# A change to a kernel

A Trainium2 kernel in Tile. Each change is traced through the code before it is run; then its result is given, and at the end why.

## The inputs

From the reference program:

~~~python
D_MODEL = 1024
BATCH = 1
SEQ = 1024
DEPTH = 1
CTX_LEN = 256
GRID_W = 64
D_SSM = D_MODEL
SSM_HEADDIM = 64
SSM_HEADS = D_SSM // SSM_HEADDIM
SSM_GROUPS = 2
D_STATE = 128
D_CONV = 5
CHUNK = 128
D_POOL = D_MODEL
POOL_WINDOWS = (2, 4, 8, 16)
POOL_GROUP = D_POOL // len(POOL_WINDOWS)
D_MIX = D_SSM + D_POOL
D_XBC = D_SSM + 2 * SSM_GROUPS * D_STATE
D_IN_PROJ = D_SSM + D_XBC + 2 * SSM_HEADS + D_POOL
D_FF = 4 * D_MODEL
EPS = 1e-6
IN_SPLITS = (D_SSM, D_SSM + D_XBC, D_SSM + D_XBC + 2 * SSM_HEADS)
kernel_name = "hybrid_ssd_pool_dit_block"
_first_inputs = setup_inputs
_narrow_inputs = setup_inputs
~~~

The reference program's inputs, by name, type and shape:

~~~text
x: float32 [1, 1024, 1024]
c: float32 [1, 1024]
ctx: float32 [1, 256, 1024]
c_ctx: float32 [1024]
w_ada: float32 [1, 1024, 6144]
b_ada: float32 [1, 6144]
pre_mix_g: float32 [1, 1024]
post_mix_g: float32 [1, 1024]
pre_mlp_g: float32 [1, 1024]
post_mlp_g: float32 [1, 1024]
w_in: float32 [1, 1024, 3616]
conv_w: float32 [1, 5, 1536]
conv_b: float32 [1, 1536]
dt_bias: float32 [1, 2, 16]
a_log: float32 [1, 2, 16]
d_skip: float32 [1, 16]
ssm_norm_w: float32 [1, 1024]
pool_w: float32 [1, 4, 256, 256]
pool_scale: float32 [1, 1024]
w_out: float32 [1, 2048, 1024]
w_mlp1: float32 [1, 1024, 4096]
w_mlp2: float32 [1, 4096, 1024]
~~~

## The kernel

This version passes the check below. Parts that the changes do not touch are left out, as marked.

~~~python
from contextlib import ExitStack
import numpy as np
import concourse.bass as bass
import concourse.tile as tile
from concourse import mybir
F32 = mybir.dt.float32
F32R = mybir.dt.float32r
AF = mybir.ActivationFunctionType
ALU = mybir.AluOpType
PSUM = bass.MemoryType.PSUM
DRAM = bass.MemoryType.DRAM
P = 128
KT = 8
T = 1024
TB = 512
TC = 256
NB = T // TB
NCL = T // P
NCC = TC // P
H = 16
GW = 64
GR = T // GW
EPS = 1e-6
WINDOWS = (2, 4, 8, 16)
_VEC = {}
_NV = 0
for _name, _n in (
    ("cc", 16), ("b_ada", 48), ("pre_mix_g", 8), ("post_mix_g", 8), ("pre_mlp_g", 8),
    ("post_mlp_g", 8), ("conv_w", 60), ("conv_b", 12), ("ssm_w", 8), ("pool_s", 8), ("d_skip", 8),
):
    _VEC[_name] = (_NV, _NV + _n)
    _NV += _n
_MATS = ("ident", "U", "L", "SU", "SL", "ones", "c1024", "c512", "sel")
PX, PB, PC, PZ, PU = 0, 8, 10, 12, 20
# ... lines 35 to 43 stand in the diff
    psy = ctx.enter_context(tc.tile_pool(name="psy", bufs=1, space=PSUM))
    psm = ctx.enter_context(tc.tile_pool(name="psm", bufs=2, space=PSUM))
    poolA = ctx.enter_context(tc.tile_pool(name="poolA", bufs=4))
    wp = ctx.enter_context(tc.tile_pool(name="wp", bufs=2))
    def dense_ps(name):
        return psd.tile([P, TB], F32, tag="d", name=name)
    def pair_ps(name):
        return psm.tile([P, 2, TB], F32, tag="m", name=name)
    def misc_ps(name):
# ... lines 53 to 62 stand in the diff
    sy.dma_start(mats, A["mats"])
    M = {n: mats[:, i, :] for i, n in enumerate(_MATS)}
# ... lines 65 to 73 stand in the diff
        tt(lo[:, :k], raw[:, :k], hi[:, :k].bitcast(F32), ALU.subtract)
        return hi, lo
    W = A["w_in"]
    order = [W[PB], W[PB + 1]] + [W[PX + m] for m in range(8)]
# ... lines 78 to 86 stand in the diff
    for q in range(4):
        if q:
# ... lines 89 to 103 stand in the diff
        fetch(i + 2)
        return loaded[i]
    def mm3(out, w, rhs, k0=0, kn=KT, rk0=0, start=True, stop=True, cols=None):
        whi, wlo = w
        rhi, rlo = rhs
        c = slice(None) if cols is None else cols
        for k in range(kn):
            a, b = whi[:, k0 + k, :], wlo[:, k0 + k, :]
            r, s = rhi[:, rk0 + k, c], rlo[:, rk0 + k, c]
            pe.matmul(out, a, r, start=start and k == 0, stop=False)
            pe.matmul(out, a, s, start=False, stop=False)
            pe.matmul(out, b, r, start=False, stop=stop and k == kn - 1)
    def split(src, hi, lo):
# ... lines 117 to 145 stand in the diff
            tt(q, r, r, ALU.mult)
            stt(q, q, -0.5, v, ALU.mult, ALU.mult)
            stt(r, q, 1.5, r, ALU.add, ALU.mult)
# ... lines 149 to 162 stand in the diff
    hctx = new_pool(esR, "hctx", 1, side="right")
    hc_hi = hctx.tile([P, KT, TC], F32R, name="hc_hi")
    hc_lo = hctx.tile([P, KT, TC], F32R, name="hc_lo")
# ... lines 166 to 172 stand in the diff
    for j in range(4):
        for hf in range(2):
# ... lines 175 to 180 stand in the diff
        sy.dma_start(x_t, A["xT"][b])
        xb.append(x_t)
    wdt = const.tile([P, KT, 32], F32, name="wdt")
# ... lines 184 to 202 stand in the diff
                      start=True, stop=True)
        for half in range(2):
            tt(
                ada1[:, half * 8 + 2 * j : half * 8 + 2 * j + 2, :],
                pt[:, 4 * half : 4 * half + 4].rearrange("p (a b) -> p a b", b=2),
                V("b_ada", half * 8 + 2 * j, 2).unsqueeze(2).broadcast_to([P, 2, 2]),
                ALU.add,
            )
        stt(
            G1[:, 2 * j : 2 * j + 2, :],
            ada1[:, 8 + 2 * j : 8 + 2 * j + 2, :],
            1.0,
            V("pre_mix_g", 2 * j, 2).unsqueeze(2).broadcast_to([P, 2, 2]),
            ALU.add,
            ALU.mult,
# ... lines 218 to 233 stand in the diff
                          h_lo[b][:, k, :], st0)
                if k % 2:
                    yield
    def step(g, n=1):
        for _ in range(n):
            next(g, None)
    esS = ctx.enter_context(ExitStack())
    ssd = new_pool(esS, "ssd", 1)
    w_l = ssd.tile([P, 2, NCL, H], F32, name="w_l")
    et_l = ssd.tile([P, NCL, 2, H], F32, name="et_l")
    LH = ssd.tile([P, KT, 2, P], F32R, name="LH")
    RH = [ssd.tile([P, TB], F32R, name=f"RH{i}") for i in range(2)]
# ... lines 246 to 254 stand in the diff
    rows_d = dram.tile([H, 2, NCL, P], F32, name="rows_d")
# ... lines 256 to 261 stand in the diff
        ps = dense_ps("dt_ps")
        for k in range(KT):
            g = k % 4
            o = ps[32 * g : 32 * g + 32, :n]
            pe.matmul(o, wdt[:, k, :], hl[0][:, k, :].bitcast(F32), start=k < 4, stop=False)
        for k in range(KT):
            g = k % 4
            o = ps[32 * g : 32 * g + 32, :n]
            pe.matmul(o, wdt[:, k, :], hl[1][:, k, :].bitcast(F32), start=False, stop=k >= 4)
        act(out, ps[:, :n], AF.Copy)
    def dt_chain(raws, nch, w_o, et_o, lat, pool):
# ... lines 273 to 279 left out
        for c0 in range(0, nch, 4):
            nc_ = min(4, nch - c0)
            pt = misc_ps("dtT")
            for c in range(nc_):
                pe.transpose(pt[:, c * P : (c + 1) * P], raws[:, (c0 + c) * P : (c0 + c + 1) * P], M["ident"])
            pv = pt[:, : nc_ * P].rearrange("p (c g d h) -> p d g c h", g=4, d=2, h=H)
            for d in range(2):
                o = v[:, d, c0 : c0 + nc_]
                tt(o, pv[:, d, 0], dtb[:, d].unsqueeze(1).broadcast_to([P, nc_, H]), ALU.add)
                for g in range(1, 4):
                    tt(o, pv[:, d, g], o, ALU.add)
        e, s, q, p, dt = new("e"), new("s"), new("q"), new("p"), new("dt")
        act(fl(q), fl(v), AF.Abs)
        act(fl(e), fl(q), AF.Exp, scale=-1.0)
        yield
        ve.tensor_scalar(out=fl(s), in0=fl(e), scalar1=2.0, scalar2=None, op0=ALU.add)
        ve.reciprocal(out=fl(s), in_=fl(s))
        stt(fl(s), fl(e), 2.0, fl(s), ALU.mult, ALU.mult)
        stt(fl(q), fl(s), 0.25, fl(s), ALU.mult, ALU.mult)
        ve.tensor_scalar(out=fl(p), in0=fl(q), scalar1=1.0 / 17.0, scalar2=None, op0=ALU.mult)
# ... lines 300 to 306 left out
        if lat:
            ve.tensor_scalar(out=fl(e), in0=fl(dt), scalar1=1e-37, scalar2=None, op0=ALU.max)
            act(fl(q), fl(e), AF.Ln)
            pa = pair_ps("rows")
# ... lines 311 to 327 left out
            for hh in range(2):
                for d in range(2):
                    g = 2 * hh + d
                    for b in range(NB):
                        src = lh_d[hh::2, d, 4 * b : 4 * b + 4].rearrange("m c l t -> (c l) m t")
                        gp.dma_start(LH[32 * g + 2 : 32 * g + 18, :, b], src)
        pb = misc_ps("suf")
        pe.matmul(pb[:, 0:nn], M["SU"], dA[:, 0], start=True, stop=True)
        pe.matmul(pb[:, nn : 2 * nn], M["SL"], dA[:, 1], start=True, stop=True)
        pe.matmul(pb[:, 2 * nn : 4 * nn], M["ones"], fl(dA), start=True, stop=True)
        act(fl(w_o), pb[:, : 2 * nn], AF.Exp)
        if lat:
            pbt = pb[:, 2 * nn : 4 * nn].rearrange("p (d c h) -> p d c h", d=2, h=H)
            act(et_o[:, :, 0], pbt[:, 0], AF.Exp)
            for c in range(nch):
                act(et_o[:, c, 1], pbt[:, 1, nch - 1 - c], AF.Exp)
        else:
            act(fl(et_o), pb[:, 2 * nn : 4 * nn], AF.Exp)
        tt(fl(w_o), fl(w_o), fl(dt), ALU.mult)
    def conv_taps(pad, n, i, out, center=None):
        w0, _ = _VEC["conv_w"]
        def wc(j):
            return vec[:, w0 + i * 5 + j : w0 + i * 5 + j + 1]
        if center is None:
            ve.tensor_scalar(out=out, in0=pad[:, 2 : 2 + n], scalar1=wc(2), scalar2=V("conv_b", i, 1),
                             op0=ALU.mult, op1=ALU.add)
        for j in (0, 1, 3, 4):
            stt(out, pad[:, j : j + n], wc(j), out, ALU.mult, ALU.add)
    def conv_center(ps, i, out):
        w0, _ = _VEC["conv_w"]
        act(out, ps, AF.Identity, bias=V("conv_b", i, 1), scale=vec[:, w0 + i * 5 + 2 : w0 + i * 5 + 3])
    hc = (hc_hi, hc_lo)
    esC = ctx.enter_context(ExitStack())
    cp = new_pool(esC, "cp", 1)
    padc = cp.tile([P, 10, TC + 4], F32, name="padc")
    ve.memset(padc[:, :, 0:2], 0.0)
    ve.memset(padc[:, :, TC + 2 : TC + 4], 0.0)
    Bc = cp.tile([P, 2, NCC, P], F32, name="Bc")
    xn = x_norm()
    step(xn)
    for i in range(10):
        w = next_piece()
# ... lines 370 to 376 stand in the diff
        pass
    esR.close()
    ssb = new_pool(esS, "ssb", 1, side="right")
    Btok = ssb.tile([P, 2, NCL, P], F32, name="Btok")
    Cf = ssb.tile([P, 2, T], F32, name="Cf")
    CB = ssb.tile([P, 2, NCL, P], F32, name="CB")
    def ctx_work():
        ch = dt_chain(dtr_c, NCC, w_c, et_c, False, cp)
        step(ch)
        fs = {}
        def feat(i):
            f = cp.tile([P, TC], F32, tag="cfeat", name="cfeat", bufs=3)
            conv_taps(padc[:, i], TC, (8, 9, 0, 1, 2, 3, 4, 5, 6, 7)[i], f)
            act(f, f, AF.Silu)
            fs[i] = f
        def flip(i):
            f = fs.pop(i)
            pt = misc_ps("cT")
            for c in range(NCC):
                pe.transpose(pt[:, c * P : (c + 1) * P], f[:, c * P : (c + 1) * P], M["ident"])
            if i < 2:
                act(Bc[:, i].rearrange("p a b -> p (a b)"), pt[:, :TC], AF.Copy)
                return
            m = i - 2
            xt = cp.tile([P, TC], F32, tag="cxt", name="cxt", bufs=2)
            act(xt, pt[:, :TC], AF.Copy)
            xw = cp.tile([P, 2, NCC, P], F32, tag="cxw", name="cxw", bufs=3)
            for d in range(2):
                tt(
                    xw[:, d].rearrange("p c (h q) -> p c h q", h=2),
                    xt.rearrange("p (c h q) -> p c h q", c=NCC, h=2),
                    w_c[:, d, :, 2 * m : 2 * m + 2].unsqueeze(3).broadcast_to([P, NCC, 2, 64]),
                    ALU.mult,
# ... lines 410 to 444 left out
    def dense_blocks(w, evict, order_=(0, 1)):
        for b in order_:
            ps = dense_ps("dn")
            mm3(ps, w, hb[b])
            evict(b, ps)
# ... lines 450 to 467 left out
    for i in range(4):
# ... lines 469 to 471 left out
        def ev(b, ps):
            act(pad[:, 2 + b * TB : 2 + (b + 1) * TB], ps, AF.Copy)
            conv_center(ps, 8 + i, out[:, b * TB : (b + 1) * TB])
# ... lines 475 to 484 left out
    for _ in lat_dt:
        pass
    for _ in cw:
        pass
    def bc_group(g):
        for half in range(2):
            cs_ = slice(half * 4, half * 4 + 4)
            pt = misc_ps("BT")
            for c in range(4):
                cc = half * 4 + c
# ... lines 495 to 497 left out
            for c in range(4):
                cc = half * 4 + c
# ... lines 500 to 507 left out
    xp = new_pool(es1, "xp", 1)
# ... lines 509 to 512 left out
    def xs_tokens(m, f):
        xt = xp2.tile([P, NCL, P], F32, tag="xst", name="xst")
        xw = xp.tile([P, NCL, 2, P], F32, tag="xw", name="xw")
        pt = pair_ps("xT")
        for half in range(2):
            for c in range(4):
                cc = half * 4 + c
                pe.transpose(pt[:, half, c * P : (c + 1) * P], f[:, cc * P : (cc + 1) * P], M["ident"])
            cs_ = slice(half * 4, half * 4 + 4)
# ... lines 522 to 530 left out
    def xs_states(m, xw):
# ... lines 532 to 535 left out
        for j0 in (0, 4):
# ... lines 537 to 542 left out
            for j in js:
                prev_s = S0 if j == 0 else S[:, j - 1]
                tt(
                    S[:, j].rearrange("p d (h q) -> p d h q", h=2),
                    prev_s.rearrange("p d (h q) -> p d h q", h=2),
                    et_l[:, j, :, 2 * m : 2 * m + 2].unsqueeze(3).broadcast_to([P, 2, 2, 64]),
                    ALU.mult,
                )
                tt(S[:, j].rearrange("p d q -> p (d q)"), S[:, j].rearrange("p d q -> p (d q)"),
                   st[:, j - j0], ALU.add)
        return S0, S
    def state_in(S, d, cc):
        j = cc - 1 if d == 0 else NCL - 2 - cc
        return S[0][:, d] if j < 0 else S[1][:, j, d]
    def load_rows(m, b):
        rh = RH[(2 * m + b) % 2]
        bs = slice(4 * b, 4 * b + 4)
        for l in range(2):
            gp.dma_start(rh[l : P : 32, :], rh_d[2 * m : 2 * m + 2, :, l, bs, :].rearrange("h d c t -> (h d) (c t)"))
        E = xp2.tile([P, 2, TB], F32, tag="E", name="E")
        for hh in range(2):
            sy.dma_start(
                E[hh * 64 : (hh + 1) * 64].rearrange("p d (c t) -> p d c t", t=P),
                rows_d[2 * m + hh : 2 * m + hh + 1, :, bs, :].broadcast_to([64, 2, 4, P]),
            )
        return rh, E
    def decays(m, b, rh, D, hh):
        pa = pair_ps("arg")
        for d, mask in ((0, NSL), (1, NSU)):
# ... lines 572 to 578 stand in the diff
        for hh in range(2):
            tt(D[:, hh, 0], D[:, hh, 0],
               CB[:, g, 4 * b : 4 * b + 4].rearrange("p c t -> p (c t)"), ALU.mult)
    def off_out(m, b, S, E):
        g = m // 4
        po = pair_ps("off")
        for c in range(4):
            cc = b * 4 + c
            for d in range(2):
                pe.matmul(po[:, d, c * P : (c + 1) * P], state_in(S, d, cc), Cf[:, g, cc * P : (cc + 1) * P],
                          start=True, stop=True)
        tt(E, po, E, ALU.mult)
        tt(E[:, 0], E[:, 0], E[:, 1], ALU.add)
    def y_out(m, b, D, E, xt, xsf, zs):
        yp = psy.tile([P, TB], F32, tag="y", name="y")
        for c in range(4):
            cc = b * 4 + c
            for hh in range(2):
                sl = slice(hh * 64, hh * 64 + 64)
                pe.matmul(yp[sl, c * P : (c + 1) * P], xt[:, cc, sl], D[:, hh, 0, c * P : (c + 1) * P],
                          start=True, stop=True)
        bs = slice(b * TB, (b + 1) * TB)
        stt(xsf[:, bs], xsf[:, bs], V("d_skip", m, 1), yp, ALU.mult, ALU.add)
# ... lines 602 to 607 stand in the diff
        if pv is not None:
            pf, pzs, pxt, pS = pv
            rh0, E0 = load_rows(q, 0)
            rh1, E1 = load_rows(q, 1)
            D = xp.tile([P, 2, 2, TB], F32, tag="D", name="D")
            act(E0, E0, AF.Exp)
            decays(q, 0, rh0, D, 0)
        if m < 8:
            w = next_piece()
            f = xp2.tile([P, T], F32, tag="xsf", name="xsf")
            def ev(b, ps):
                act(pad[:, 2 + b * TB : 2 + (b + 1) * TB], ps, AF.Copy)
                conv_center(ps, m, f[:, b * TB : (b + 1) * TB])
            dense_blocks(w, ev, (0,))
        if pv is not None:
# ... lines 623 to 628 stand in the diff
        if pv is not None:
            y_out(q, 0, D, E0, pxt, pf, pzs)
            act(pzs[:, TB:], pzs[:, TB:], AF.Silu)
        if m < 8:
            act(f, f, AF.Silu)
            w = next_piece()
            zs = xp2.tile([P, T], F32, tag="zs", name="zs")
            dense_blocks(w, lambda b, ps: act(zs[:, :TB], ps, AF.Silu), (0,))
            xt, xw = xs_tokens(m, f)
        if pv is not None:
            D = xp.tile([P, 2, 2, TB], F32, tag="D", name="D")
            act(E1, E1, AF.Exp)
            decays(q, 1, rh1, D, 0)
            decays(q, 1, rh1, D, 1)
            off_out(q, 1, pS, E1)
            mats_y(q, 1, D)
        if m < 8:
            dense_blocks(w, lambda b, ps: act(zs[:, TB:], ps, AF.Copy), (1,))
        if pv is not None:
            y_out(q, 1, D, E1, pxt, pf, pzs)
        if m < 8:
            S = xs_states(m, xw)
# ... lines 651 to 822 stand in the diff
        ps = dense_ps("m1")
# ... lines 824 to 830 stand in the diff
                 poolB.tile([P, KT, TB], F32R, tag="B", name="hid_lo")) for b in range(NB)]
    hid = new_hid()
    n1 = mix_norm(1)
# ... lines 834 to 841 stand in the diff
        w = next_piece()
        mlp1(w, 1, m, hid, t3)
    esO.close()
    mlp = new_pool(ctx, "mlp", 1)
    acc = [mlp.tile([P, KT, TB], F32, name=f"acc{b}") for b in range(NB)]
    def accumulate(ps, b, m, cols, first):
        if first:
            act(acc[b][:, m, cols], ps, AF.Copy)
        else:
            tt(acc[b][:, m, cols], acc[b][:, m, cols], ps, ALU.add)
    full = slice(0, TB)
    for q in range(4):
        if q:
            hid = new_hid()
            for m in range(8):
                w = next_piece()
                for b in range(NB):
                    mlp1(w, b, m, hid, mlp)
        if q == 3:
            break
        for m in range(8):
            w = next_piece()
            for b in range(NB):
                ps = dense_ps("m2")
                mm3(ps, w, hid[b])
                accumulate(ps, b, m, full, q == 0)
    wq = []
    for half in range(2):
        wq.append((poolA.tile([P, 4, KT, P], F32R, tag="A", name="wq_hi"),
# ... lines 871 to 898 stand in the diff
    step(parts[0])
    step(parts[2])
    step(parts[1])
    step(parts[2])
def _pieces(w):
    k, n = w.shape
    return np.ascontiguousarray(w.reshape(k // P, P, n // P, P).transpose(2, 1, 0, 3))
def _cols(v):
    return np.ascontiguousarray(v.reshape(-1, P).T)
def _layout(x, c, ctx, c_ctx, w_ada, b_ada, pre_mix_g, post_mix_g, pre_mlp_g, post_mlp_g, w_in,
            conv_w, conv_b, dt_bias, a_log, d_skip, ssm_norm_w, pool_w, pool_scale, w_out, w_mlp1,
            w_mlp2):
    f = np.float32
    a = {}
    a["xT"] = np.ascontiguousarray(x[0].T.reshape(KT, P, NB, TB).transpose(2, 1, 0, 3))
    a["ctxT"] = np.ascontiguousarray(ctx[0].T.reshape(KT, P, TC).transpose(1, 0, 2))
    vec = [
        np.stack([_cols(c[0]), _cols(c_ctx)], axis=2).reshape(P, 16),
        _cols(b_ada[0]), _cols(pre_mix_g[0]), _cols(post_mix_g[0]), _cols(pre_mlp_g[0]),
        _cols(post_mlp_g[0]),
# ... lines 919 to 924 left out
    mats = {
        "ident": np.eye(P), "U": i[:, None] <= i[None, :], "L": i[:, None] >= i[None, :],
        "SU": i[:, None] > i[None, :], "SL": i[:, None] < i[None, :], "ones": np.ones((P, P)),
        "c1024": np.full((P, P), 1 / (32 * 1024)), "c512": np.full((P, P), 1 / (32 * 512)),
        "sel": (i[:, None] % 32) == i[None, :],
    }
    a["mats"] = np.stack([np.asarray(mats[n], f) for n in _MATS], axis=1)
# ... lines 932 to 946 left out
    for wd in WINDOWS:
# ... lines 948 to 972 left out
~~~

## The check

Each version is built for the chip and then run in the instruction-level simulator with its race detector on. The run must end, and the outputs must be finite and agree with the reference within bounds. A version can fail by a data race, a semaphore race, a deadlock, NaN or inf, wrong values, a read of memory that it has not written, or a refusal by the build. The simulator fills memory that was never written with NaN and refuses most reads of bytes that still belong to an earlier tile. Tile gives a tile its slot at its first write; tiles of one tag take their slots in the order in which the code first writes them, while other ready work may be reordered; a deadlock over slots is found when the kernel is built. The race detector takes semaphore waits and drains, with what follows from them, as order. Queue order serves between TensorE's matmuls and transposes, except in the row-tile case below; on another engine it does not order a compute instruction's write after an earlier compute instruction's read, whatever the distance. It also counts as data races, when nothing orders them, two engines on one PSUM bank and 32-partition quadrant, reads included; two matmuls from different row tiles of one tiling mode into one bank and quadrant; and two Pool instructions in which different Q7 cores both read or both write the same 16 partitions, the cores being counted from each operand's start partition. A wait on an engine's compute instruction covers its earlier compute instructions. Most reads of SBUF or PSUM bytes last written under another tensor's name are refused, padding included.

## Change 1, to the kernel above

~~~diff
--- before.py
+++ after.py
@@ -35,9 +35,15 @@
 def hybrid_block(ctx, tc, A):
     nc = tc.nc
     ve, ac, gp, pe, sy = nc.vector, nc.scalar, nc.gpsimd, nc.tensor, nc.sync
+    class Pool:
+        def __init__(self, stack, name, bufs, width=TB, **kw):
+            kw.setdefault("reuse_waits", "tile")
+            self.pool = stack.enter_context(tc.tile_pool(name=name, bufs=bufs, **kw))
+            self.width = width
+        def tile(self, *a, **kw):
+            return self.pool.tile(*a, **kw)
     def new_pool(stack, name, bufs, **kw):
-        kw.setdefault("reuse_waits", "tile")
-        return stack.enter_context(tc.tile_pool(name=name, bufs=bufs, **kw))
+        return Pool(stack, name, bufs, **kw)
     const = ctx.enter_context(tc.tile_pool(name="const", bufs=1))
     dram = ctx.enter_context(tc.tile_pool(name="dram", bufs=1, space=DRAM))
     psd = ctx.enter_context(tc.tile_pool(name="psd", bufs=3, space=PSUM))
@@ -53,10 +59,15 @@
         return pair_ps(name)[:, 0]
     def stt(out, in0, s, in1, op0, op1):
         ve.scalar_tensor_tensor(out=out, in0=in0, scalar=s, in1=in1, op0=op0, op1=op1)
+    def stt_acc(out, a, b, total):
+        ve.scalar_tensor_tensor(out=out, in0=a, scalar=1.0, in1=b, op0=ALU.mult, op1=ALU.mult,
+                                accum_out=total)
     def tt(out, a, b, op, eng=ve):
         eng.tensor_tensor(out=out, in0=a, in1=b, op=op)
     def act(out, in_, f, bias=0.0, scale=1.0):
-        ac.activation(out=out, in_=in_, func=f, bias=bias, scale=scale)
+        return ac.activation(out=out, in_=in_, func=f, bias=bias, scale=scale)
+    def ln_exp_tables():
+        tc.keep_in_program_order(ac.preload_act_table_set("natural_log_exp_and_others"))
     vec = const.tile([P, _NV], F32, name="vec")
     sy.dma_start(vec, A["vec"])
     mats = const.tile([P, len(_MATS), P], F32, name="mats")
@@ -65,9 +76,11 @@
     def V(name, i=0, n=None):
         a, b = _VEC[name]
         return vec[:, a + i : (b if n is None else a + i + n)]
-    def load_piece(src, k=KT):
+    def load_raw(src, k=KT):
         raw = wp.tile([P, KT, P], F32, tag="raw", name="raw")
         sy.dma_start(raw[:, :k], src)
+        return raw, k
+    def split_raw(raw, k=KT):
         hi = wp.tile([P, KT, P], F32R, tag="whi", name="whi")
         act(hi[:, :k], raw[:, :k], AF.Copy)
         lo = wp.tile([P, KT, P], F32R, tag="wlo", name="wlo")
@@ -78,9 +91,11 @@
     order += [W[PB], W[PB + 1], W[PC], W[PC + 1]]
     for m in range(8):
         order += [W[PX + m], W[PZ + m]]
-    for gi in (3, 2, 1, 0):
-        order += [W[PU + 2 * gi], W[PU + 2 * gi + 1], ("pool", gi)]
-    order += [A["w_out"][1, 0], A["w_out"][1, 1], A["w_out"][0, 0], A["w_out"][0, 1]]
+    for gi in range(3):
+        order += [W[PU + 2 * gi], W[PU + 2 * gi + 1]]
+    order += [A["w_out"][0, 0], A["w_out"][0, 1], W[PU + 6], W[PU + 7]]
+    order += [("pool", gi) for gi in range(4)]
+    order += [A["w_out"][1, 0], A["w_out"][1, 1]]
     for m in (2, 3, 4, 5, 6, 7, 4, 5, 6, 7):
         order += [A["w_out"][1, m], A["w_out"][0, m]]
     order += [A["w_mlp1"][m] for m in range(8)] * 2
@@ -89,15 +104,19 @@
             order += [A["w_mlp1"][q * 8 + m] for m in range(8)]
         if q < 3:
             order += [A["w_mlp2"][q, m] for m in range(8)]
-    loaded = []
+    raws, loaded = [], []
     used = [0]
+    def fetch_raw(upto):
+        while len(raws) < min(upto, len(order)):
+            src = order[len(raws)]
+            if isinstance(src, tuple):
+                raws.append(load_raw(A["pool_w"][src[1]].rearrange("p m k c -> p (m k) c"), 4))
+            else:
+                raws.append(load_raw(src))
     def fetch(upto):
         while len(loaded) < min(upto, len(order)):
-            src = order[len(loaded)]
-            if isinstance(src, tuple):
-                loaded.append(load_piece(A["pool_w"][src[1]].rearrange("p m k c -> p (m k) c"), 4))
-            else:
-                loaded.append(load_piece(src))
+            fetch_raw(len(loaded) + 1)
+            loaded.append(split_raw(*raws[len(loaded)]))
     def next_piece():
         i = used[0]
         used[0] += 1
@@ -117,29 +136,32 @@
         act(hi, src, AF.Copy)
         tt(lo, src, hi.bitcast(F32), ALU.subtract)
     class SumSq:
-        def __init__(self, n, nk, name):
+        def __init__(self, n, nk, name, pool):
             self.pair = pair_ps(name)
             self.ps = self.pair[:, 0]
-            self.n, self.nk, self.k, self.q = n, nk, 0, []
-        def add(self, src, pool):
-            sq = pool.tile([P, TB], F32, tag="sq", name="sq", bufs=4)
-            act(sq[:, : self.n], src, AF.Square)
+            self.n, self.nk, self.k, self.q, self.pool = n, nk, 0, [], pool
+        def tmp(self):
+            return self.pool.tile([P, self.pool.width], F32, tag="sq", name="sq", bufs=4)[:, : self.n]
+        def add(self, src, later=False):
+            sq = self.tmp()
+            act(sq, src, AF.Square)
             self.q.append(sq)
-            if len(self.q) == 4:
-                for g in range(4):
-                    pe.matmul(self.ps[32 * g : 32 * g + 32, : self.n], M["ones"][:, :32],
-                              self.q[g][:, : self.n], start=self.k == 0, stop=self.k + 4 == self.nk)
-                self.q = []
-                self.k += 4
-        def rstd(self, comb, pool):
+            if len(self.q) == 4 and not later:
+                self.round()
+        def round(self):
+            for g in range(4):
+                pe.matmul(self.ps[32 * g : 32 * g + 32, : self.n], M["ones"][:, :32], self.q[g],
+                          start=self.k == 0, stop=self.k + 4 == self.nk)
+            self.q = []
+            self.k += 4
+        def rstd(self, comb):
             n = self.n
-            part = pool.tile([P, TB], F32, tag="sq", name="part", bufs=4)[:, :n]
+            part = self.tmp()
             act(part, self.ps[:, :n], AF.Copy)
             tot = self.pair[:, 1]
             pe.matmul(tot[:, :n], M[comb], part, start=True, stop=True)
-            v = pool.tile([P, TB], F32, tag="sq", name="rs_v", bufs=4)[:, :n]
-            r = pool.tile([P, TB], F32, tag="rs_r", name="rs_r", bufs=1)[:, :n]
-            q = pool.tile([P, TB], F32, tag="sq", name="rs_q", bufs=4)[:, :n]
+            v, q = self.tmp(), self.tmp()
+            r = self.pool.tile([P, self.pool.width], F32, tag="rs_r", name="rs_r", bufs=1)[:, :n]
             ve.tensor_scalar(out=v, in0=tot[:, :n], scalar1=EPS, scalar2=None, op0=ALU.add)
             act(q, v, AF.Ln)
             act(r, q, AF.Exp, scale=-0.5)
@@ -149,14 +171,14 @@
             return r
     def modulated(src, r, G, sh, hi, lo, pool):
         n = src.shape[-1]
-        t = pool.tile([P, TB], F32, tag="modt", name="modt", bufs=2)[:, :n]
+        t = pool.tile([P, pool.width], F32, tag="modt", name="modt", bufs=2)[:, :n]
         stt(t, src, G, r, ALU.mult, ALU.mult)
         act(hi, t, AF.Identity, bias=sh)
         stt(lo, t, sh, hi.bitcast(F32), ALU.add, ALU.subtract)
     ada1 = const.tile([P, 16, 2], F32, name="ada1")
     G1 = const.tile([P, 8, 2], F32, name="G1")
     ada2 = const.tile([P, 32], F32, name="ada2")
-    cs = const.tile([P, 8, 2], F32, name="cs")
+    cs = const.tile([P, 8, 32], F32, name="cs")
     dtb = const.tile([P, 2, H], F32, name="dtb")
     aneg = const.tile([P, 2, H], F32, name="aneg")
     esR = ctx.enter_context(ExitStack())
@@ -166,7 +188,9 @@
     st0 = new_pool(esR, "st0", 1, side="right")
     esW = ctx.enter_context(ExitStack())
     stW = new_pool(esW, "stW", 1, side="right")
-    act(cs.rearrange("p a b -> p (a b)"), V("cc"), AF.Silu)
+    gp.memset(cs, 0.0)
+    act(cs[:, :, 0:2], V("cc").rearrange("p (a b) -> p a b", b=2), AF.Silu)
+    ln_exp_tables()
     xc = stW.tile([P, KT, TC], F32, name="xc")
     sy.dma_start(xc, A["ctxT"])
     wada = []
@@ -175,6 +199,8 @@
             w = stW.tile([P, 4, TB], F32, tag="wada", name="wada", bufs=4)
             sy.dma_start(w, A["w_ada1"][j][:, 4 * hf : 4 * hf + 4])
             wada.append(w)
+        if j == 1:
+            fetch_raw(2)
     xb = []
     for b in range(NB):
         x_t = st0.tile([P, KT, TB], F32, name=f"xb{b}")
@@ -184,19 +210,20 @@
     sy.dma_start(wdt, A["w_dt"])
     sy.dma_start(dtb.rearrange("p a b -> p (a b)"), A["dt_bias"].broadcast_to([P, 32]))
     sy.dma_start(aneg.rearrange("p a b -> p (a b)"), A["a_log"].broadcast_to([P, 32]))
-    ssq = SumSq(TC, KT, "rc")
+    ssq = SumSq(TC, KT, "rc", st0)
     for k in range(KT):
-        ssq.add(xc[:, k, :], st0)
-    rc = ssq.rstd("c1024", st0)
-    row = stW.tile([P, TB], F32, name="row")
-    ve.memset(row, 0.0)
-    for j in range(4):
+        ssq.add(xc[:, k, :])
+    rc = ssq.rstd("c1024")
+    def ada_mm(j):
         ps = dense_ps("adaps")
         for k in range(KT):
             g = k % 4
-            pe.matmul(ps[32 * g : 32 * g + 2, :], cs[:, k, :], wada[2 * j + k // 4][:, k % 4, :], start=k < 4, stop=k >= 4)
-        for g in range(4):
-            act(row[32 * g : 32 * g + 2, :], ps[32 * g : 32 * g + 2, :], AF.Copy)
+            pe.matmul(ps[32 * g : 32 * g + 32, :], cs[:, k, :], wada[2 * j + k // 4][:, k % 4, :],
+                      start=k < 4, stop=k >= 4)
+        row = stW.tile([P, TB], F32, tag="row", name="row", bufs=2)
+        act(row, ps, AF.Copy)
+        return row
+    def ada_cols(j, row):
         pt = misc_ps("adat")
         for i in range(4):
             pe.matmul(pt[:, 2 * i : 2 * i + 2], row[:, i * P : (i + 1) * P], M["sel"][:, :2],
@@ -218,16 +245,27 @@
         )
         for k in (2 * j, 2 * j + 1):
             modulated(xc[:, k, :], rc, G1[:, k, 1:2], ada1[:, k, 1:2], hc_hi[:, k, :], hc_lo[:, k, :], st0)
+    rows_ = []
+    for j in range(4):
+        rows_.append(ada_mm(j))
+        if j:
+            ada_cols(j - 1, rows_[j - 1])
+        if j == 2:
+            fetch(2)
+    ada_cols(3, rows_[3])
     esW.close()
     h_hi = [poolA.tile([P, KT, TB], F32R, tag="A", name=f"h_hi{b}") for b in range(NB)]
     h_lo = [poolA.tile([P, KT, TB], F32R, tag="A", name=f"h_lo{b}") for b in range(NB)]
     hb = [(h_hi[b], h_lo[b]) for b in range(NB)]
     def x_norm():
         for b in range(NB):
-            ssq = SumSq(TB, KT, f"rx{b}")
-            for k in range(KT):
-                ssq.add(xb[b][:, k, :], st0)
-            r = ssq.rstd("c1024", st0)
+            ssq = SumSq(TB, KT, f"rx{b}", st0)
+            for half in range(2):
+                for k in range(4 * half, 4 * half + 4):
+                    ssq.add(xb[b][:, k, :], later=True)
+                yield
+                ssq.round()
+            r = ssq.rstd("c1024")
             yield
             for k in range(KT):
                 modulated(xb[b][:, k, :], r, G1[:, k, 0:1], ada1[:, k, 0:1], h_hi[b][:, k, :],
@@ -246,9 +284,6 @@
     NSL = ssd.tile([P, P], F32R, name="NSL")
     NSU = ssd.tile([P, P], F32R, name="NSU")
     Ir = ssd.tile([P, P], F32R, name="Ir")
-    act(NSL, M["SL"], AF.Copy, scale=-(2.0 ** 100))
-    act(NSU, M["SU"], AF.Copy, scale=-(2.0 ** 100))
-    act(Ir, M["ident"], AF.Copy)
     w_c = ssd.tile([P, 2, NCC, H], F32, name="w_c")
     et_c = ssd.tile([P, 2, NCC, H], F32, name="et_c")
     s0_d = dram.tile([KT, P, 2, P], F32, name="s0_d")
@@ -256,6 +291,9 @@
     rh_d = dram.tile([H, 2, 2, NCL, P], F32, name="rh_d")
     lh_d = dram.tile([H, 2, NCL, 4, P], F32, name="lh_d")
     yg_d = dram.tile([KT, P, T], F32, name="yg_d")
+    act(NSL, M["SL"], AF.Copy, scale=-(2.0 ** 100))
+    act(NSU, M["SU"], AF.Copy, scale=-(2.0 ** 100))
+    act(Ir, M["ident"], AF.Copy)
     act(aneg, aneg, AF.Exp)
     ve.tensor_scalar(out=aneg, in0=aneg, scalar1=-1.0, scalar2=None, op0=ALU.mult)
     def dt_dense(hl, n, out):
@@ -370,7 +408,7 @@
         ps = dense_ps("c_ps")
         mm3(ps[:, :TC], w, hc)
         act(padc[:, i, 2 : TC + 2], ps[:, :TC], AF.Copy)
-        step(xn)
+        step(xn, 2 if i < 6 else 1)
     dtr_c = cp.tile([P, TC], F32, name="dtr_c")
     dt_dense(hc, TC, dtr_c)
     for _ in xn:
@@ -572,7 +610,7 @@
             g = 32 * (2 * hh + d)
             pe.matmul(pa[:, d], mask, Ir.unsqueeze(1).broadcast_to([P, 4, P]), start=True, stop=False)
             pe.matmul(pa[:, d], LH[g : g + 18, m, b], rh[g : g + 18, :], start=False, stop=True)
-        act(D[:, hh], pa, AF.Exp)
+        return act(D[:, hh], pa, AF.Exp)
     def mats_y(m, b, D):
         g = m // 4
         tt(D[:, :, 0], D[:, :, 0], D[:, :, 1], ALU.add)
@@ -602,6 +640,13 @@
         tt(xsf[:, bs], xsf[:, bs], E[:, 0], ALU.add)
         tt(zs[:, bs], zs[:, bs], xsf[:, bs], ALU.mult)
         sy.dma_start(yg_d[m][:, bs], zs[:, bs])
+    crow = xp.tile([P, 1024], F32, name="crow")
+    sy.dma_start(crow, A["c_row"].broadcast_to([P, 1024]))
+    act(crow, crow, AF.Silu)
+    def ada_rest(i):
+        wt = xp.tile([P, 1024], F32, tag="wa2", name="wa2")
+        sy.dma_start(wt, A["w_ada2"][i])
+        stt_acc(wt, wt, crow, ada2[:, i : i + 1])
     pv = None
     for m in range(9):
         q = m - 1
@@ -623,6 +668,8 @@
             decays(q, 0, rh0, D, 1)
             off_out(q, 0, pS, E0)
             mats_y(q, 0, D)
+            for i in range(4 * q, 4 * q + 4):
+                ada_rest(i)
         if m < 8:
             dense_blocks(w, ev, (1,))
             conv_taps(pad, T, m, f, True)
@@ -651,172 +698,202 @@
             pv = (f, zs, xt, S)
     es1.close()
     esS.close()
+    ln_exp_tables()
+    Gm = const.tile([P, 8], F32, name="Gm")
+    G2 = const.tile([P, 8], F32, name="G2")
+    Gf = const.tile([P, 8], F32, name="Gf")
+    sh2 = ada2[:, 8:16]
+    tt(ada2, ada2, V("b_ada", 16, 32), ALU.add)
+    tt(Gm, ada2[:, 0:8], V("post_mix_g"), ALU.mult)
+    stt(G2, ada2[:, 16:24], 1.0, V("pre_mlp_g"), ALU.add, ALU.mult)
+    tt(Gf, ada2[:, 24:32], V("post_mlp_g"), ALU.mult)
     poolB = new_pool(ctx, "poolB", 4)
-    pm = [(poolB.tile([P, KT, TB], F32R, tag="B", name=f"pm_hi{b}"),
-           poolB.tile([P, KT, TB], F32R, tag="B", name=f"pm_lo{b}")) for b in range(NB)]
+    yn = [(poolB.tile([P, KT, TB], F32R, tag="B", name=f"yn_hi{b}"),
+           poolB.tile([P, KT, TB], F32R, tag="B", name=f"yn_lo{b}")) for b in range(NB)]
+    d_d = dram.tile([KT, P, T], F32, name="d_d")
     esU = ctx.enter_context(ExitStack())
     up = new_pool(esU, "up", 1)
+    esY = ctx.enter_context(ExitStack())
+    yp_ = new_pool(esY, "ypool", 1, side="right", width=256)
     WM = WINDOWS[-1]
-    pending = None
-    def pool_mm(gi, w, dvs):
+    BOX = GR * GW
+    def y_norm():
         for b in range(NB):
-            bs = slice(b * 8, (b + 1) * 8)
-            dh = up.tile([P, 2, TB], F32R, tag="dh", name="dh")
-            dl = up.tile([P, 2, TB], F32R, tag="dl", name="dl")
-            for k in range(2):
-                split(dvs[k][:, bs, :].rearrange("p a b -> p (a b)"), dh[:, k], dl[:, k])
-            for mm in range(2):
-                m = gi * 2 + mm
-                ps = dense_ps("pw")
-                mm3(ps, w, (dh, dl), k0=mm * 2, kn=2)
-                act(pm[b][0][:, m], ps, AF.Copy, scale=V("pool_s", m, 1))
-                stt(pm[b][1][:, m], ps, V("pool_s", m, 1), pm[b][0][:, m].bitcast(F32), ALU.mult,
-                    ALU.subtract)
-    for gi in (3, 2, 1, 0):
+            for g in range(2):
+                for hf in range(2):
+                    c0 = b * TB + hf * 256
+                    yts = []
+                    ssq = SumSq(256, 4, "ry", yp_)
+                    for k in range(4):
+                        yt = yp_.tile([P, 256], F32, tag="yt", name="yt", bufs=4)
+                        sy.dma_start(yt, yg_d[4 * g + k, :, c0 : c0 + 256])
+                        ssq.add(yt, later=True)
+                        yts.append(yt)
+                    yield
+                    ssq.round()
+                    r = ssq.rstd("c512")
+                    for k in range(4):
+                        t = yp_.tile([P, 256], F32, tag="ytmp", name="ytmp", bufs=2)
+                        stt(t, yts[k], V("ssm_w", 4 * g + k, 1), r, ALU.mult, ALU.mult)
+                        cs_ = slice(hf * 256, hf * 256 + 256)
+                        split(t, yn[b][0][:, 4 * g + k, cs_], yn[b][1][:, 4 * g + k, cs_])
+                    yield
+    def box_tile(name, l):
+        return up.tile([P, BOX], F32, tag=("ra", "rb")[l % 2], name=name)
+    def box_input(gi, w):
+        wd = WINDOWS[gi]
+        h2 = wd // 2
+        nc0 = GW + wd - 1
+        cu_t = up.tile([P, GR * (GW + WM - 1)], F32, tag="cu", name="cu", bufs=2)
+        cu = cu_t[:, : GR * nc0].rearrange("p (a b) -> p a b", b=nc0)
+        gp.memset(cu[:, :, 0:h2], 0.0)
+        if h2 > 1:
+            gp.memset(cu[:, :, h2 + GW :], 0.0)
+        def ev(b, ps):
+            act(cu[:, b * 8 : (b + 1) * 8, h2 : h2 + GW], ps.rearrange("p (a b) -> p a b", b=GW), AF.Copy)
+        dense_blocks(w, ev)
+        return cu
+    def box_diff(gi, m, cu, ic):
         wd = WINDOWS[gi]
         h2 = wd // 2
         lev = wd.bit_length() - 1
-        nr0, nc0 = GR + wd - 1, GW + wd - 1
+        nh = 1 if wd == 2 else 2
+        ru_t = up.tile([P, (GR + WM - 1) * GW], F32, tag="ru", name="ru")
+        ru = ru_t[:, : (GR + wd - 1) * GW].rearrange("p (a b) -> p a b", b=GW)
+        gp.memset(ru[:, 0:h2, :], 0.0)
+        if h2 > 1:
+            gp.memset(ru[:, h2 + GR :, :], 0.0)
+        nr = GR // nh
+        for hf in range(nh):
+            src, n = cu[:, hf * nr : (hf + 1) * nr, :], GW + wd - 1
+            for l in range(lev):
+                s_ = 1 << l
+                n -= s_
+                if l == lev - 1:
+                    dst = ru[:, h2 + hf * nr : h2 + (hf + 1) * nr, :]
+                else:
+                    dst = box_tile("bc", l)[:, : nr * n].rearrange("p (a b) -> p a b", b=n)
+                tt(dst, src[:, :, 0:n], src[:, :, s_ : s_ + n], ALU.add)
+                src = dst
+        dv = up.tile([P, GR, GW], F32, tag="dv", name="dv")
+        ncl = GW // nh
+        for hf in range(nh):
+            cs_ = slice(hf * ncl, (hf + 1) * ncl)
+            src, n = ru[:, :, cs_], GR + wd - 1
+            for l in range(lev):
+                s_ = 1 << l
+                n -= s_
+                dst = box_tile("br", l)[:, : n * ncl].rearrange("p (a b) -> p a b", b=ncl)
+                tt(dst, src[:, 0:n, :], src[:, s_ : s_ + n, :], ALU.add)
+                src = dst
+            tt(dv[:, :, cs_], src, ic[:, :, cs_], ALU.mult)
+        tt(dv, dv, cu[:, :, h2 : h2 + GW], ALU.subtract)
+        sy.dma_start(d_d[m], dv.rearrange("p a b -> p (a b)"))
+    yn_steps = y_norm()
+    part = {}
+    for gi in range(4):
         ic = up.tile([P, GR, GW], F32, tag="ic", name="ic")
         sy.dma_start(ic.rearrange("p a b -> p (a b)"), A["icnt"][gi : gi + 1, :].broadcast_to([P, T]))
-        dvs = []
+        if gi == 3:
+            for _ in yn_steps:
+                pass
+            for m in range(2):
+                w = next_piece()
+                for b in range(NB):
+                    if (m, b) == (1, 1):
+                        part[m, b] = psy.tile([P, TB], F32, tag="y", name="mixq")
+                    else:
+                        part[m, b] = dense_ps("mixp")
+                    mm3(part[m, b], w, yn[b], stop=False)
         for mm in range(2):
             m = gi * 2 + mm
-            if mm == 0:
-                ru_t = up.tile([P, (GR + WM - 1) * GW], F32, tag="ru", name="ru")
-                ru = ru_t[:, : nr0 * GW].rearrange("p (a b) -> p a b", b=GW)
-                gp.memset(ru[:, 0:h2, :], 0.0)
-                if h2 > 1:
-                    gp.memset(ru[:, h2 + GR :, :], 0.0)
-                cu_t = up.tile([P, GR * (GW + WM - 1)], F32, tag="cu", name="cu")
-                cu = cu_t[:, : GR * nc0].rearrange("p (a b) -> p a b", b=nc0)
-                gp.memset(cu, 0.0)
-            w = next_piece()
-            def ev(b, ps):
-                act(ru[:, h2 + b * 8 : h2 + (b + 1) * 8, :], ps.rearrange("p (a b) -> p a b", b=GW), AF.Copy)
-            dense_blocks(w, ev)
-            if pending is not None and mm == 0:
-                pool_mm(*pending)
-                pending = None
-            src, nr = ru, nr0
-            for l in range(lev):
-                s_ = 1 << l
-                nr -= s_
-                if l == lev - 1:
-                    dst = cu[:, :, h2 : h2 + GW]
-                else:
-                    t_ = up.tile([P, (GR + WM - 2) * GW], F32, tag=("ra", "rb")[l % 2], name="box")
-                    dst = t_[:, : nr * GW].rearrange("p (a b) -> p a b", b=GW)
-                tt(dst, src[:, 0:nr, :], src[:, s_ : s_ + nr, :], ALU.add)
-                src = dst
-            src, ncl = cu, nc0
-            for l in range(lev):
-                s_ = 1 << l
-                ncl -= s_
-                t_ = up.tile([P, (GR + WM - 2) * GW], F32, tag=("ra", "rb")[l % 2], name="box")
-                dst = t_[:, : GR * ncl].rearrange("p (a b) -> p a b", b=ncl)
-                tt(dst, src[:, :, 0:ncl], src[:, :, s_ : s_ + ncl], ALU.add)
-                src = dst
-            dv = up.tile([P, GR, GW], F32, tag="dv", name="dv", bufs=2)
-            tt(dv, src, ic, ALU.mult)
-            tt(dv, dv, ru[:, h2 : h2 + GR, :], ALU.subtract)
-            dvs.append(dv)
-        pending = (gi, next_piece(), dvs)
-    pool_mm(*pending)
+            cu = box_input(gi, next_piece())
+            box_diff(gi, m, cu, ic)
+            if gi < 3:
+                step(yn_steps, 3)
+    esY.close()
+    pm = [(poolA.tile([P, KT, TB], F32R, tag="A", name=f"pm_hi{b}"),
+           poolA.tile([P, KT, TB], F32R, tag="A", name=f"pm_lo{b}")) for b in range(NB)]
+    esD = ctx.enter_context(ExitStack())
+    dp = new_pool(esD, "dp", 1, side="right")
+    for gi in range(4):
+        w = next_piece()
+        for b in range(NB):
+            dr = dp.tile([P, 2, TB], F32, tag="dr", name="dr")
+            sy.dma_start(dr, d_d[2 * gi : 2 * gi + 2, :, b * TB : (b + 1) * TB].rearrange("k p t -> p k t"))
+            dh = dp.tile([P, 2, TB], F32R, tag="dh", name="dh")
+            dl = dp.tile([P, 2, TB], F32R, tag="dl", name="dl")
+            split(dr, dh, dl)
+            ps = pair_ps("pw")
+            for mm in range(2):
+                m = gi * 2 + mm
+                mm3(ps[:, mm], w, (dh, dl), k0=mm * 2, kn=2)
+                act(pm[b][0][:, m], ps[:, mm], AF.Copy, scale=V("pool_s", m, 1))
+                stt(pm[b][1][:, m], ps[:, mm], V("pool_s", m, 1), pm[b][0][:, m].bitcast(F32), ALU.mult,
+                    ALU.subtract)
+    esD.close()
     esU.close()
     esO = ctx.enter_context(ExitStack())
     mp = new_pool(esO, "mp", 1)
     t3 = new_pool(esO, "t3", 1)
     mix = [mp.tile([P, KT, TB], F32, name=f"mix{b}") for b in range(NB)]
     x1_d = dram.tile([NB, P, KT, TB], F32, name="x1_d")
-    yn = [(poolA.tile([P, KT, TB], F32R, tag="A", name=f"yn_hi{b}"),
-           poolA.tile([P, KT, TB], F32R, tag="A", name=f"yn_lo{b}")) for b in range(NB)]
+    mix_sq = {}
     def mix_out(m, b, ps):
         act(mix[b][:, m], ps, AF.Copy)
-    part = {}
     for m in range(2):
         w = next_piece()
         for b in range(NB):
-            part[m, b] = dense_ps("mixp") if (m, b) != (1, 1) else psy.tile([P, TB], F32, tag="y", name="mixq")
-            mm3(part[m, b], w, pm[b], stop=False)
-    def y_norm(g, b):
-        yt = mix[b][:, 4 * g : 4 * g + 4]
-        sy.dma_start(yt, yg_d[4 * g : 4 * g + 4, :, b * TB : (b + 1) * TB].rearrange("k p t -> p k t"))
-        ssq = SumSq(TB, 4, "ry")
-        for k in range(4):
-            ssq.add(yt[:, k], t3)
-        r = ssq.rstd("c512", t3)
-        for k in range(4):
-            tmp = t3.tile([P, TB], F32, tag="modt", name="ytmp", bufs=2)
-            stt(tmp, yt[:, k], V("ssm_w", 4 * g + k, 1), r, ALU.mult, ALU.mult)
-            split(tmp, yn[b][0][:, 4 * g + k], yn[b][1][:, 4 * g + k])
-    for b in range(NB):
-        for g in range(2):
-            y_norm(g, b)
-    for m in range(2):
-        w = next_piece()
-        for b in range(NB):
-            mm3(part[m, b], w, yn[b], start=False)
+            mm3(part[m, b], w, pm[b], start=False)
             mix_out(m, b, part[m, b])
-    crow = mix[1][:, 6:8].rearrange("p a b -> p (a b)")
-    sy.dma_start(crow, A["c_row"].broadcast_to([P, 1024]))
-    act(crow, crow, AF.Silu)
-    Gm = const.tile([P, 8], F32, name="Gm")
-    G2 = const.tile([P, 8], F32, name="G2")
-    Gf = const.tile([P, 8], F32, name="Gf")
-    sh2 = ada2[:, 8:16]
-    def ada_rest(i0, i1):
-        for i in range(i0, i1):
-            wt = wp.tile([P, KT, P], F32, tag="raw", name="wa2").rearrange("p a b -> p (a b)")
-            sy.dma_start(wt, A["w_ada2"][i])
-            ve.scalar_tensor_tensor(out=wt, in0=wt, scalar=1.0, in1=crow, op0=ALU.mult, op1=ALU.mult,
-                                    accum_out=ada2[:, i : i + 1])
     hm = [None, None]
     def mix_norm(b):
-        ssq = SumSq(TB, KT, "mms")
+        ssq = SumSq(TB, KT, "mms", t3)
         for k in range(KT):
-            ssq.add(mix[b][:, k], t3)
-        r = ssq.rstd("c1024", t3)
+            ssq.add(mix[b][:, k])
+        r = ssq.rstd("c1024")
         yield
-        ssq = SumSq(TB, KT, "xms")
-        for k in range(KT):
-            xr = t3.tile([P, TB], F32, tag="modt", name="xr", bufs=2)
-            sy.dma_start(xr, A["xT"][b][:, k])
-            stt(mix[b][:, k], mix[b][:, k], Gm[:, k : k + 1], r, ALU.mult, ALU.mult)
-            tt(mix[b][:, k], mix[b][:, k], xr, ALU.add)
-            ssq.add(mix[b][:, k], t3)
+        ssq = SumSq(TB, KT, "xms", t3)
+        for half in range(2):
+            for k in range(4 * half, 4 * half + 4):
+                xr = t3.tile([P, TB], F32, tag="modt", name="xr", bufs=2)
+                sy.dma_start(xr, A["xT"][b][:, k])
+                stt(mix[b][:, k], mix[b][:, k], Gm[:, k : k + 1], r, ALU.mult, ALU.mult)
+                tt(mix[b][:, k], mix[b][:, k], xr, ALU.add)
+                ssq.add(mix[b][:, k], later=True)
+            yield
+            ssq.round()
         sy.dma_start(x1_d[b], mix[b])
-        r = ssq.rstd("c1024", t3)
+        r = ssq.rstd("c1024")
         yield
         hh = poolA.tile([P, KT, TB], F32R, tag="A", name="hm_hi")
         hl = poolA.tile([P, KT, TB], F32R, tag="A", name="hm_lo")
+        hm[b] = (hh, hl)
         for k in range(KT):
             modulated(mix[b][:, k], r, G2[:, k : k + 1], sh2[:, k : k + 1], hh[:, k], hl[:, k], t3)
-        hm[b] = (hh, hl)
-    def out_unit(m, blocks):
+            if k == 3:
+                yield
+    def out_unit(m, blocks, after=None):
         w = next_piece()
         pss = []
         for b in blocks:
             pss.append(dense_ps("mixp"))
             mm3(pss[-1], w, pm[b], stop=False)
+        if after:
+            step(after)
         w = next_piece()
         for b, ps in zip(blocks, pss):
             mm3(ps, w, yn[b], start=False)
             mix_out(m, b, ps)
-    for i, m in enumerate((2, 3)):
-        ada_rest(8 * i, 8 * i + 8)
+        if after:
+            step(after)
+    for m in (2, 3):
         out_unit(m, (0, 1))
-    for i, m in enumerate((4, 5, 6, 7)):
-        ada_rest(16 + 4 * i, 20 + 4 * i)
+    for m in (4, 5, 6, 7):
         out_unit(m, (0,))
-    tt(ada2, ada2, V("b_ada", 16, 32), ALU.add)
-    tt(Gm, ada2[:, 0:8], V("post_mix_g"), ALU.mult)
-    stt(G2, ada2[:, 16:24], 1.0, V("pre_mlp_g"), ALU.add, ALU.mult)
-    tt(Gf, ada2[:, 24:32], V("post_mlp_g"), ALU.mult)
     n0 = mix_norm(0)
     for m in (4, 5, 6, 7):
-        out_unit(m, (1,))
-        step(n0)
+        out_unit(m, (1,), n0)
     for _ in n0:
         pass
     def mlp1(w, b, m, hid, pool):
@@ -824,7 +901,7 @@
         mm3(ps, w, hm[b])
         r = pool.tile([P, TB], F32, tag="modt", name="relu", bufs=2)
         act(r, ps, AF.Relu)
-        tt(r, r, r, ALU.mult)
+        act(r, r, AF.Square)
         split(r, hid[b][0][:, m], hid[b][1][:, m])
     def new_hid():
         return [(poolB.tile([P, KT, TB], F32R, tag="B", name="hid_hi"),
@@ -834,8 +911,7 @@
     for m in range(8):
         w = next_piece()
         mlp1(w, 0, m, hid, t3)
-        if m in (0, 3, 5):
-            step(n1)
+        step(n1)
     for _ in n1:
         pass
     for m in range(8):
@@ -871,28 +947,28 @@
                    poolA.tile([P, 4, KT, P], F32R, tag="A", name="wq_lo")))
     def final(b, cols):
         n = cols.stop - cols.start
-        ssq = SumSq(n, KT, "fms")
-        for half in range(2):
-            for m in range(half * 4, half * 4 + 4):
-                wh, wl = wq[half]
-                if b == 0:
-                    raw = wp.tile([P, KT, P], F32, tag="raw", name="raw")
-                    sy.dma_start(raw, A["w_mlp2"][3, m])
-                    act(wh[:, m % 4], raw, AF.Copy)
-                    tt(wl[:, m % 4], raw, wh[:, m % 4].bitcast(F32), ALU.subtract)
-                ps = dense_ps("m2")
-                mm3(ps[:, :n], (wh[:, m % 4], wl[:, m % 4]), hid[b], cols=cols)
-                accumulate(ps[:, :n], b, m, cols, False)
-                ssq.add(acc[b][:, m, cols], mlp)
+        ssq = SumSq(n, KT, "fms", mlp)
+        for m in range(KT):
+            wh, wl = wq[m // 4]
+            if b == 0:
+                raw, _ = load_raw(A["w_mlp2"][3, m])
+                act(wh[:, m % 4], raw, AF.Copy)
+                tt(wl[:, m % 4], raw, wh[:, m % 4].bitcast(F32), ALU.subtract)
+            ps = dense_ps("m2")
+            mm3(ps[:, :n], (wh[:, m % 4], wl[:, m % 4]), hid[b], cols=cols)
+            accumulate(ps[:, :n], b, m, cols, False)
+            ssq.add(acc[b][:, m, cols])
+            act(acc[b][:, m, cols], acc[b][:, m, cols], AF.Copy, scale=Gf[:, m : m + 1])
         yield
-        r = ssq.rstd("c1024", mlp)
-        for k in range(KT):
-            xr = mlp.tile([P, TB], F32, tag="modt", name="x1r", bufs=2)
-            sy.dma_start(xr[:, :n], x1_d[b][:, k, cols])
-            stt(acc[b][:, k, cols], acc[b][:, k, cols], Gf[:, k : k + 1], r, ALU.mult, ALU.mult)
-            tt(acc[b][:, k, cols], acc[b][:, k, cols], xr[:, :n], ALU.add)
-            if k % 4 == 3:
-                sy.dma_start(A["out"][b][:, k - 3 : k + 1, cols], acc[b][:, k - 3 : k + 1, cols])
+        r = ssq.rstd("c1024")
+        for h0 in (0, 4):
+            ks = slice(h0, h0 + 4)
+            for k in range(h0, h0 + 4):
+                xr = mlp.tile([P, TB], F32, tag="modt", name="x1r", bufs=2)
+                sy.dma_start(xr[:, :n], x1_d[b][:, k, cols])
+                tt(acc[b][:, k, cols], acc[b][:, k, cols], r, ALU.mult)
+                tt(acc[b][:, k, cols], acc[b][:, k, cols], xr[:, :n], ALU.add)
+            sy.dma_start(A["out"][b][:, ks, cols], acc[b][:, ks, cols])
     parts = [final(0, full), final(1, slice(0, 256)), final(1, slice(256, 512))]
     step(parts[0])
     step(parts[1])
~~~

### Trace

1. The hunks, in order.
 - A `Pool` wrapper adds `width`. `act` returns its instruction. `stt_acc` and `ln_exp_tables` are new.
 - Weight loading splits into `load_raw` and `split_raw`, and `order` is rearranged around the pool weights and `w_out`.
 - `SumSq` gains a pool, `later` and `round`. `cs` grows to `[P, 8, 32]` with a memset. The ada rows become whole-bank copies.
 - `x_norm` yields more often. `ada_rest` moves into the SSD loop, with `crow` and `wa2` in `xp`.
 - The tail is rewritten: `yn` sits in `poolB`, `pm` in `poolA` tag "A", and `d_d` in DRAM. `y_norm` becomes a generator, box sums run in halves, and early `part` matmuls use tag "d" and `psy`.
 - `mix_norm`, `out_unit`, `mlp1` and `final` are re-stepped.

2. Wrapper. `new_pool` returns `Pool`, whose `tile` forwards every argument. Each printed call carries its own `name`, so one-line forwarding does not merge named tiles. `const`, `psd`, `psm`, `psy`, `poolA` and `wp` remain plain pools, and none of them is asked for `.width`.

3. Pieces. Does the consumer order match `order`?
 - After the eight PX/PZ pairs come PU+0 to PU+5, `w_out[0,0]`, `w_out[0,1]`, PU+6, PU+7, the four pool pieces, then `w_out[1,0]` and `w_out[1,1]`.
 - The code takes two `box_input` pieces for each of gi 0, 1, 2. At gi 3 it takes two for `part`, then two for `box_input`. Four in the `dp` loop and two in the mix loop follow. The sequence agrees.
 - `fetch_raw(2)` writes raw tiles 0 and 1 into the two "raw" slots. `fetch` then splits them in order, so piece 2 waits for the split of piece 0.

4. Ada. `cs` is zeroed and columns 0:2 are filled, so each matmul writes 32 output columns, partitions 32g to 32g+31. Four groups cover all 128 partitions of the bank, so `act(row, ps, AF.Copy)` reads no unwritten byte. `sel` has a one at i%32 == column, which sums the four partials as before. "row" has two slots and at most two rows are live. Closed.

5. `SumSq`. The tag "sq" has 4 slots. With `later=True` four squares wait over a yield and `round` then reads them; the next four come after `round`. `rstd` takes part, v and q once the squares are consumed. `x_norm` has 7 yields per block, 14 in all. One initial step plus 6×2 + 4×1 gives 17, and a drain follows.

6. `ada_rest`. Calls at m = 1..8 give q = 0..7 and i = 4q..4q+3, so all 32 columns of `ada2` are filled before `tt(ada2, ada2, V("b_ada", 16, 32), ALU.add)`. `stt_acc` has two SBUF inputs, both starting at partition 0. The space total of that phase cannot be formed, since the declarations around `xp` are partly left out; the growth is 8 KiB per partition.

7. Box halves. The "ra"/"rb" tile is 1024 elements. For wd=16, the column pass has nr=8 and first n=78, using 624. The row pass has n=30 and ncl=32, using 960. For wd=2, nh=1 and the only row level has 16×64 = 1024. All fit. `ru` rows h2 to h2+15 are written by the last column level and the borders by memset: wd=2 needs 17 rows and has row 0 plus 16; wd=16 needs 31 and has 8 + 16 + 7.

8. `y_norm`. Each of eight (b, g, hf) trips yields twice, 16 in all. For gi 0 to 2 there are six calls of `step(yn_steps, 3)`, which is 18 steps, so it ends before gi 3. `yn` is complete when `part` reads it.

9. PSUM slots at gi 3.
 - The pool is `psd` with `bufs=3`, and `dense_ps` gives every tile `tag="d"`. `psy` has one bank and `psm` has two pairs, so 3 + 1 + 4 = 8 banks, the whole of PSUM as the Trainium skill's PSUM page counts it.
 - The `part` loop runs (0,0): `dense_ps("mixp")`, slot 1. (0,1): slot 2. (1,0): slot 3. (1,1): `psy`. Each gets `mm3(part[m, b], w, yn[b], stop=False)`.
 - Their last accesses are far below: `mm3(part[m, b], w, pm[b], start=False)` and `mix_out`. All three "d" slots stay held until then.

10. Question: is another "d" tile wanted before those three are released?
 - In the same gi 3 iteration, after the `part` loop, comes `cu = box_input(gi, next_piece())`. It calls `dense_blocks(w, ev)`.
 - The printed body of that function is `ps = dense_ps("dn")`, `mm3(ps, w, hb[b])`, `evict(b, ps)`, run for b = 0 and 1. Its first matmul is the first write of a fourth "d" tile.
 - Tiles of one tag get slots in the order in which the code first writes them, so "dn" cannot go ahead of the three `part` tiles.

11. Can a `part` tile be released without "dn"?
 - Its closing `mm3` reads `pm[b]` for k = 0..7. `pm[b]` planes 6 and 7 are written in the `dp` loop at gi=3, from `dr` loaded from `d_d[6:8]`.
 - `d_d[6]` and `d_d[7]` are written at the end of `box_diff(3, m, ...)`, from `dv`, which is made from `cu`. `cu` is filled by `ev`, which reads the "dn" tile.
 - `pm` also takes tag "A" slots held by `h_hi`/`h_lo`, whose last readers are these same `dense_blocks` matmuls.
 - So "dn" waits for a `part` slot, and every `part` slot waits for data that comes out of "dn". No reordering breaks the cycle, because each edge is a data dependency or the tag's own order.

12. Does a gi 0 to 2 trip meet this? No: there `dense_ps("dn")` tiles are read by `ev` and released at once. The `dp` loop draws from `pair_ps("pw")`, so it does not add to the "d" demand; gi 3 alone does.

13. The rest, briefly.
 - `hm[0]` takes the slots of `pm[0]` after `out_unit(7, (0,))`.
 - `mix_norm` has five yields against eight steps.
 - `final` scales `acc` by `Gf` after `ssq.add` has squared it, then multiplies by r, which keeps the product.

14. Weighing. The slot cycle at gi 3 holds on every schedule and shows as the build assigns slots, before any simulation. The SBUF growth in the SSD phase is only a possibility, since that total cannot be formed. The forecast is a deadlock over the "d" slots of `psd`.

Verdict before the run: it deadlocks (chance of passing: 3 in 100).

### Result

The version deadlocked.

~~~text
DeadlockException: Deadlock detected!
Tile ru_4988 (needed by I-4989, InstMemset from kernel.py::763) is waiting for a slot of tag 'ru' (without tag= or offset=, a tile's tag is its name) of pool 'up' (bufs=1); all of that tag's slots are held by ru_4889.
Tile dn_4837 (needed by I-4838, InstMatmult from kernel.py::132) is waiting for a slot of tag 'd' of pool 'psd' (bufs=3); all of that tag's slots are held by mixp_4722, mixp_4747, mixp_4778.
Tile whi_4929 (needed by I-4930, InstActivation from kernel.py::68) is waiting for a slot of tag 'whi' (without tag= or offset=, a tile's tag is its name) of pool 'wp' (bufs=2); all of that tag's slots are held by whi_4774, whi_4830.
Tile raw_5086 (needed by I-5087, InstDMACopy from kernel.py::81) is waiting for a slot of tag 'raw' (without tag= or offset=, a tile's tag is its name) of pool 'wp' (bufs=2); all of that tag's slots are held by raw_4927, raw_5034.
Tile dr_5092 (needed by I-5093, InstDMACopy from kernel.py::823) is waiting for a slot of tag 'dr' (without tag= or offset=, a tile's tag is its name) of pool 'dp' (bufs=1); all of that tag's slots are held by dr_5063.
Tile dh_5065 (needed by I-5067, InstActivation from kernel.py::68) is waiting for a slot of tag 'dh' (without tag= or offset=, a tile's tag is its name) of pool 'dp' (bufs=1); all of that tag's slots are held by dh_5042.
If the tiles on a line above must be live at the same time, raise bufs= for their tag or give some of them another tag.
  line 1044, in kernel: with tile.TileContext(nc) as tc, ExitStack() as ctx:
~~~

## Trying a fix

Steps 9 to 11 found it: `dn_4837` wants a "d" slot of `psd` (bufs=3) held by `mixp_4722`, `mixp_4747` and `mixp_4778`. The other lines follow from it. The parts need accumulators that leave "d" slots for `dense_blocks`; one `psm` pair holds both blocks of m = 0.

~~~diff
--- before.py
+++ after.py
@@ -798,8 +798,11 @@
             for _ in yn_steps:
                 pass
+            mix_pair = pair_ps("mixpair")
             for m in range(2):
                 w = next_piece()
                 for b in range(NB):
-                    if (m, b) == (1, 1):
+                    if m == 0:
+                        part[m, b] = mix_pair[:, b]
+                    elif b == 1:
                         part[m, b] = psy.tile([P, TB], F32, tag="y", name="mixq")
                     else:
~~~

One "d" slot stays held, so two serve "dn". The pair keeps one of two "m" slots until `mix_out(0, 1)`; `y_norm` has ended, and the four-trip "pw" loop, two pairs a trip, can reuse the other slot because each pair is evacuated at once. The blocks lie in separate banks, so their accumulations do not meet. PSUM use is unchanged. The risk left is a second fault in the changed kernel, which the deadlock kept from running. Chance of passing: 82 in 100.

The patched version passed the check.

The run confirms that the deadlock over "d" is gone and that no second fault shows; the patched version was not run on a chip. The patch cures the fault for the check and keeps the early `part` matmuls. It gives up one of the two `psm` pairs until `mix_out(0, 1)`, so two "pw" pairs cannot be live together. Opening only m = 0 early would by the count also leave a "d" slot, with the piece of m = 1 moved back in `order`; that was not run.

## Why change 1 failed

A tile holds one of its tag's `bufs` slots from its first write to its last use, here the read in `mix_out`. A cycle closes where a new tile of the tag finds every slot held and no holder can reach its last use without work that depends on the new tile.

The kernel before the change also held three "d" tiles and `psy`, but only `y_norm` ran before the closing matmuls, and its `SumSq` uses `pair_ps`; no `dense_ps` intervened.

On a chip. The build stops while the instructions are being ordered, so no program exists and nothing reaches a chip.

The trace in hindsight. Steps 9 to 11 decided it, and the message bears them out. Recounted, these hold: 8 banks, 14 yields against 17 steps in `x_norm`, 16 against 18 in `y_norm`, five against eight in `mix_norm`, and box sizes 624, 960 and 1024.

Step 6 left the SBUF total open because of left-out declarations. That doubt is settled by the patched version, which keeps the same 8 KiB of `crow` and `wa2` and passes, so the space suffices. The 8 KiB of step 6 counts only `crow` and `wa2`; `cs` in `const` also grows, from 16 to 256 fp32 values per partition, which is 960 bytes more.

To carry over. When a change moves work between a tile's first write and its last use, count the tag's slots against every new tile of that tag in the interval. Where they run out, check whether any holder can reach its last use without the new tile.
